# A change to a kernel

A Trainium2 kernel in raw Bass. Each change is traced through the code before it is run; then its result is given, and at the end why.

## The inputs

From the reference program:

~~~python
D_MODEL = 1024
BATCH = 1
SEQ = 1024
DEPTH = 2
CHUNK = 64
N_MIXERS = 2
POOL_WINDOWS = (2, 4, 8, 16)
N_POOL_GROUPS = len(POOL_WINDOWS)
POOL_GROUP = D_MODEL // N_POOL_GROUPS
N_HEADS = 8
HEAD_DIM = D_MODEL // N_HEADS
CONV_WIDTH = 4
D_FF = 4 * D_MODEL
RMS_EPS = 1e-6
PROJ_WIDTH = 4 * D_MODEL + 2 * N_HEADS
N_POOL_LAYERS = (DEPTH + 1) // 2
N_MLSTM_LAYERS = DEPTH // 2
kernel_name = "hybrid_pool_mlstm_sandwich_trunk"
_drawn_inputs = setup_inputs
def setup_inputs(seed: int = 0) -> dict:
    key = jax.random.key(seed)
    ks = jax.random.split(key, 20)
    nrm = jax.random.normal
    f32 = jnp.float32
    x = nrm(ks[0], (BATCH, SEQ, D_MODEL), f32)
    mix_pre_g = 1.0 + 0.02 * nrm(ks[1], (DEPTH, D_MODEL), f32)
    mix_post_g = 1.0 + 0.02 * nrm(ks[2], (DEPTH, D_MODEL), f32)
    ffn_pre_g = 1.0 + 0.02 * nrm(ks[3], (DEPTH, D_MODEL), f32)
    ffn_post_g = 1.0 + 0.02 * nrm(ks[4], (DEPTH, D_MODEL), f32)
    pool_w = nrm(ks[5], (N_POOL_LAYERS, N_POOL_GROUPS, POOL_GROUP, POOL_GROUP), f32) * POOL_GROUP ** -0.5
    pool_b = 0.02 * nrm(ks[6], (N_POOL_LAYERS, D_MODEL), f32)
    pool_scale = 1.0 + 0.1 * nrm(ks[7], (N_POOL_LAYERS, D_MODEL), f32)
    mlstm_w_in = nrm(ks[8], (N_MLSTM_LAYERS, D_MODEL, PROJ_WIDTH), f32) * D_MODEL ** -0.5
    mlstm_conv_w = nrm(ks[9], (N_MLSTM_LAYERS, CONV_WIDTH, 2 * D_MODEL), f32) * CONV_WIDTH ** -0.5
    mlstm_conv_b = 0.02 * nrm(ks[10], (N_MLSTM_LAYERS, 2 * D_MODEL), f32)
    mlstm_i_bias = 0.1 * nrm(ks[11], (N_MLSTM_LAYERS, N_HEADS), f32)
    mlstm_f_bias = (jnp.linspace(3.0, 6.0, N_HEADS, dtype=f32)[None, :]
                    + 0.1 * nrm(ks[12], (N_MLSTM_LAYERS, N_HEADS), f32))
    mlstm_head_norm_w = 1.0 + 0.02 * nrm(ks[13], (N_MLSTM_LAYERS, D_MODEL), f32)
    mlstm_w_out = nrm(ks[14], (N_MLSTM_LAYERS, D_MODEL, D_MODEL), f32) * D_MODEL ** -0.5
    mlp_w1 = nrm(ks[15], (DEPTH, D_MODEL, D_FF), f32) * D_MODEL ** -0.5
    mlp_w2 = nrm(ks[16], (DEPTH, D_FF, D_MODEL), f32) * D_FF ** -0.5
    return {"x": x, "mix_pre_g": mix_pre_g, "mix_post_g": mix_post_g,
            "ffn_pre_g": ffn_pre_g, "ffn_post_g": ffn_post_g,
            "pool_w": pool_w, "pool_b": pool_b, "pool_scale": pool_scale,
            "mlstm_w_in": mlstm_w_in, "mlstm_conv_w": mlstm_conv_w, "mlstm_conv_b": mlstm_conv_b,
            "mlstm_i_bias": mlstm_i_bias, "mlstm_f_bias": mlstm_f_bias,
            "mlstm_head_norm_w": mlstm_head_norm_w, "mlstm_w_out": mlstm_w_out,
            "mlp_w1": mlp_w1, "mlp_w2": mlp_w2}
def setup_inputs(seed=0):
    import zlib
    import numpy as np
    out = dict(_drawn_inputs(seed))
    spreads = {}
    factors = {'mix_post_g': 2.89,
     'ffn_pre_g': 9.132,
     'ffn_post_g': 8.855,
     'mlstm_conv_b': 8.0,
     'mlstm_i_bias': 64.0,
     'mlstm_head_norm_w': 26.815}
    for name, (base, spread) in spreads.items():
        noise = np.random.default_rng([zlib.crc32(name.encode()), seed]).standard_normal(out[name].shape)
        drawn = base * np.exp(spread * noise) if base else spread * noise
        out[name] = __import__('jax').numpy.asarray(drawn.astype(out[name].dtype))
    for name, factor in factors.items():
        out[name] = (out[name] * factor).astype(out[name].dtype)
    return out
~~~

## The kernel

This version passes the check below. Parts that the changes do not touch are left out, as marked.

~~~python
from contextlib import ExitStack
import numpy as np
import concourse.bass as bass
from concourse import mybir
ALU = mybir.AluOpType
ACT = mybir.ActivationFunctionType
F32 = mybir.dt.float32
F32R = mybir.dt.float32r
RADD = bass.bass_isa.ReduceOp.add
P = 128
D = 1024
SEQ = 1024
HALVES = 2
T = SEQ // HALVES
KT = D // P
D_FF = 4 * D
HEADS = 8
HEAD_DIM = D // HEADS
TAPS = 4
LC = 128
# ... lines 21 to 23 left out
HALO = 16
# ... lines 25 to 34 left out
PLAIN = 8
PAIRS = (F_TILES - PLAIN) // 2
# ... lines 37 to 45 left out
BANKS = 4
STEPS = HALVES * HEADS
A11, A12, A21, A22, S1, S2, S3, S4 = range(8)
PRODUCTS = ("P1", "P5", "P6", "P2", "P7", "P3", "P4")
# ... lines 50 to 56 stand in the diff
LAST_D = (4, 5, 6, 7, 0, 1, 2, 3)
FRONT = 3 * PLAIN
H_RING = 3
EARLY = 3
AHEAD = 4
# ... lines 62 to 67 stand in the diff
V_HEAD_NORM, V_GATE_B = 160, 168
VECS = 169
C_IDENT, C_MASK = 0, P
CONSTS = P + T
NW = len(WINDOWS)
B_SELF, B_NEXT, B_FIRST = 0, NW * P, NW * (P + HALO)
# ... lines 74 to 77 left out
def step_of(n):
    if n < NP * PAIRS:
        return SECOND_ORDER[n // PAIRS], n % PAIRS
    return "N1", n - NP * PAIRS
def plan():
    p = {"block": {}, "dram": [], "unit": [], "group": {}, "evac": [], "count": [],
         "row": [], "width": [], "end": [], "plain": {}, "pair": {}, "step": {}}
# ... lines 85 to 110 left out
        for half in range(HALVES):
# ... lines 112 to 163 left out
class OwnSteps:
    def __init__(self, engine, sem):
        self.engine, self.sem, self.n = engine, sem, 0
    def begin(self, ins):
        self.n += 1
        ins.then_inc(self.sem, 1)
# ... lines 170 to 174 left out
def build(nc, x_in, x_tokens, weights, w_first, w_second, vecs_in, consts_in, bands_in, out):
# ... lines 176 to 179 left out
    PLAIN_DONE, PAIR, STEP = plan_["plain"], plan_["pair"], plan_["step"]
# ... lines 181 to 183 left out
    with ExitStack() as ctx:
        def sb(name, shape, dt=F32):
            return ctx.enter_context(nc.sbuf_tensor(name, shape, dt))
        def psum(name, shape):
            return ctx.enter_context(nc.psum_tensor(name, shape, F32))
        def sem(name):
            return ctx.enter_context(nc.semaphore(name))
# ... lines 191 to 212 left out
        with ExitStack() as arena:
            def sb1(name, shape, dt=F32):
                return arena.enter_context(nc.sbuf_tensor(name, shape, dt))
# ... lines 216 to 220 left out
            with ExitStack() as top:
                for q in ("t1", "t3", "t2"):
                    XQ_HI[q] = top.enter_context(nc.sbuf_tensor(f"x{q}_hi", [P, 4, T], F32R))
                    XQ_LO[q] = top.enter_context(nc.sbuf_tensor(f"x{q}_lo", [P, 4, T], F32R))
                raw_odd = top.enter_context(nc.sbuf_tensor("raw_odd", [P, 2 * BLK], F32))
                sums = top.enter_context(nc.sbuf_tensor("sums", [P, 4, T], F32))
            with ExitStack() as front:
                hp_hi = front.enter_context(nc.sbuf_tensor("hp_hi", [P, PLAIN, T], F32R))
                hp_lo = front.enter_context(nc.sbuf_tensor("hp_lo", [P, PLAIN, T], F32R))
                y_part = front.enter_context(nc.sbuf_tensor("y_part", [P, KT, T], F32))
# ... lines 231 to 253 left out
            m_run = sb1("m_run", [HEADS, STEPS])
        with ExitStack() as arena:
            w2 = {}
            for q in (A11, A21, A22, A12):
# ... lines 258 to 265 stand in the diff
            x_last = arena.enter_context(nc.sbuf_tensor("x_last", [P, KT, T], F32))
        def XH(half, k):
            return XQ_HI[f"{k // 4 + 1}{half + 1}"][:, k % 4, :]
        def XL(half, k):
# ... lines 270 to 292 left out
        bank = [psum(f"bank{i}", [P, T]) for i in range(BANKS)]
        core = [psum(f"core{i}", [P, T]) for i in range(4)]
        eight = bank + core
# ... lines 296 to 317 left out
        lo_ready = sem("w_lo_ready")
# ... lines 319 to 348 left out
        w2_landed = {q: [sem(f"w2_landed{q}_{c}") for c in range(W2_CHUNKS)] for q in (A11, A21, A22, A12)}
# ... lines 350 to 355 left out
        w2_sums = sem("second_weight_sums_ready")
# ... lines 357 to 359 left out
        bank_done = sem("second_bank_done")
        y_copied = sem("y_copied")
        y_added = sem("y_added")
# ... lines 363 to 399 left out
        block = ctx.enter_context(nc.Block())
# ... lines 401 to 410 left out
        CHAIN = {key: n for n, (key, *_) in enumerate(CHAINS)}
        LAST_GROUP = {("pool", 1): ("pool", 1, 7), ("lstm", 0): ("out", 1, 7), ("lstm", 1): ("out", 3, 7)}
        NORM_POST = (0, 2, 4, 6, 8, 10, 12, 13)
        NORM_PRE = (1, 3, 5, 7, 9, 11)
# ... lines 415 to 422 stand in the diff
            return "pool", chain - 1
        def evacuated(eng, key):
            who, count = EVAC[GROUPS[key]]
# ... lines 426 to 428 left out
        def plain_bank(layer, m):
            q = (POOL_GROUPS if layer == 0 else POOL_GROUPS + LSTM_GROUPS) + m
            return bank[q % BANKS]
        def plain_of_bank(layer, b, half):
            return max(m for m in range((half + 1) * PLAIN) if plain_bank(layer, m) is bank[b])
        def second_bank(d):
# ... lines 435 to 449 stand in the diff
        def bank_complete(eng, layer, kind, at, of):
            products = list(SECOND_ORDER)
            before = layer * (2 * (KT - 1) + NP * 3)
            if kind != "N0":
                before += KT - 1 + 3 * (NP if kind == "N1" else products.index(kind))
            if at < of - 1:
                eng.wait_ge(bank_done, before + at + 1)
            elif kind == "N0":
                eng.wait_ge(group_done, PLAIN_DONE[layer, 2 * PLAIN - 1])
            else:
                n = STEPS2 - 1 if kind == "N1" else (products.index(kind) + 1) * PAIRS - 1
# ... lines 461 to 467 stand in the diff
            "residual": {2: (0,), 3: (1, 2), 4: (3,), 5: (4, 5), 6: (6,), 7: (7,)},
            "square": {3: (0, 1), 4: (2,), 5: (3, 4), 6: (5, 6), 7: (7,)},
            "add": {4: (0, 1), 5: (2,), 6: (3, 4), 7: (5, 6), 8: (7,)},
# ... lines 471 to 476 left out
        def lstm_slots(b):
            return {
                "post_square": {b: (0, 1), b + 1: (2, 3), b + 2: (4, 5), b + 3: (6, 7)},
                "post_add": {b + 1: (0, 1), b + 2: (2, 3), b + 3: (4, 5), b + 4: (6, 7)},
# ... lines 481 to 483 left out
                "add": {b + 10 + i: ks for i, ks in enumerate(SIX)},
                "root_pre": {b + 17: 1}, "recip_pre": {b + 18: 1},
                "normed": {b + 19 + i: (2 * i, 2 * i + 1) for i in range(4)},
                "high": {b + 20 + i: (2 * i, 2 * i + 1) for i in range(4)},
                "low": {b + 21 + i: (2 * i, 2 * i + 1) for i in range(4)},
# ... lines 489 to 497 stand in the diff
                         P3_AT + 6: (4,), P3_AT + 7: (5,), P3_AT + 9: (6,), P3_AT + 10: (7,)},
            "square": {P3_AT + 1: (0,), P3_AT + 2: (1,), P3_AT + 4: (2,), P3_AT + 5: (3,),
                       P3_AT + 7: (4,), P3_AT + 8: (5,), P3_AT + 10: (6,), P3_AT + 11: (7,)},
            "add": {P3_AT + 2: (0,), P3_AT + 3: (1,), P3_AT + 5: (2,), P3_AT + 6: (3,),
                    P3_AT + 8: (4,), P3_AT + 9: (5,), P3_AT + 11: (6,), N1_AT: (7,)},
            "root_pre": {N1_AT + 2: 1}, "recip_pre": {N1_AT + 2: 1},
            "normed": {N1_AT + 2: (0,), N1_AT + 3: (1, 2), N1_AT + 4: (3, 4), N1_AT + 5: (5, 6), N1_AT + 6: (7,)},
            "high": {N1_AT + 3: (0, 1), N1_AT + 4: (2, 3), N1_AT + 5: (4, 5), N1_AT + 6: (6,), N1_AT + 7: (7,)},
            "low": {N1_AT + 4: (0, 1), N1_AT + 5: (2, 3), N1_AT + 6: (4, 5), N1_AT + 7: (6, 7)},
        }
        @block.sync
        def _(sp):
            def split_done(u):
                sp.wait_ge(hi_ready, u + 1)
                sp.wait_ge(lo_ready, u + 1)
# ... lines 513 to 519 left out
            def pair_load(layer, i):
                if i == 1:
                    split_done(UNIT[BLOCK["first", layer, 1, PLAIN - 1]])
                elif i >= 2:
                    split_done(PAIR[layer, i - 2, "P4"][0])
# ... lines 525 to 534 left out
            def hidden_load(layer, n):
# ... lines 536 to 540 left out
                src = h_plain_dram[k] if kind == "N1" else h_pair_dram[k, :, H_ROW[kind], :]
                sp.dma_start(h_raw[:, at % H_RAW, :], src).then_inc(h_landed[at % H_RAW], 16)
            def second_weights(layer, q, c):
                s = slice(c * W2_PER, (c + 1) * W2_PER)
                sp.dma_start(w2[q][:, s, :], w_second[layer, q, :, s, :]).then_inc(w2_landed[q][c], 16)
            def mlp(layer):
# ... lines 547 to 554 left out
                split_done(PAIR[layer, PAIRS - 2, "P4"][0])
                sp.dma_start(raw_odd[:, :].rearrange("p (i t) -> p i t", i=AHEAD),
                             w_second[layer, A11, :, 0:AHEAD, :]).then_inc(early_landed, 16)
                pairs_stored(layer, H_RAW - 1)
                for n in range(H_RAW):
# ... lines 560 to 571 stand in the diff
                    if n == PAIRS - 2 - H_RAW:
                        pairs_stored(layer, PAIRS - 1)
                        sp.wait_ge(part_stored, 16 * (layer + 1))
                        sp.dma_start(y[0][:, :, :], y_part_dram).then_inc(part_landed, 16)
                    if n + H_RAW < STEPS2:
# ... lines 577 to 584 stand in the diff
                    if 0 <= m < PLAIN:
                        load(BLOCK["second", layer, 1, m])
            loads(0, POOL_BLOCKS)
            mlp(0)
# ... lines 589 to 591 left out
            sp.wait_ge(y_added, ADDS + ADD_END["P5"])
            sp.dma_start(x_last[:, :, :], x_scratch[1].rearrange("k p t -> p k t")).then_inc(x_last_landed, 16)
        @block.tensor
        def _(pe):
            def split_ready(n):
                pe.wait_ge(hi_ready, UNIT[n] + 1)
                pe.wait_ge(lo_ready, UNIT[n] + 1)
# ... lines 599 to 605 left out
            def sum_squares(n, tiles=range(KT), o=None, order=tuple(range(KT))):
                for k in tiles:
                    at = KT * FOREGROUND.index(n) + order.index(k)
                    pe.wait_ge(sq_ready, at + 1)
                    nc.tensor.matmul((o or core[3])[:, :], ones[:, :], (end_sq[:, k, :] if n == NORMS - 1 else squares[k]),
                                     start=(k == order[0]), stop=(k == order[-1])).then_inc(sq_summed, 1)
            def three_passes(g, row, cols_of, hi, lo, tiles, before=None, after=None):
                n, o = len(tiles), bank[g % BANKS][:, :]
# ... lines 614 to 675 left out
            def plain_first(layer, half):
# ... lines 677 to 679 left out
                for f in range(PLAIN):
# ... lines 681 to 685 left out
                    elif half:
                        pe.wait_ge(part_copied, layer * KT + bank.index(plain_bank(layer, m)) + 1)
# ... lines 688 to 704 left out
            def plain_second(layer):
                for k in range(PLAIN):
# ... lines 707 to 710 left out
                    for d in ds:
# ... lines 712 to 720 left out
                        ins = nc.tensor.matmul(o, b, hp_hi[:, k, :], start=False, stop=(k == PLAIN - 1), skip_group_check=True)
                        if d == ds[-1]:
                            ins.then_inc(group_done, 1)
                        elif k == PLAIN - 1:
                            ins.then_inc(bank_done, 1)
            def pairs_first(layer):
                for i in range(PAIRS):
                    n = layer * PAIRS + i
                    x, yb, z = pair_banks(i)
                    for name in PRODUCTS:
                        u, _ = PAIR[layer, i, name]
                        if i == 0 and name in ("P5", "P6", "P7", "P4"):
                            pe.wait_ge(t_ready, 4 * layer + {"P5": 1, "P7": 2, "P6": 3, "P4": 4}[name])
# ... lines 734 to 736 left out
                        if i == 1 and name == "P1":
                            pe.wait_ge(part_copied, (layer + 1) * KT)
                        if name == "P1" and i >= 2:
                            pe.wait_ge(c21_taken, n - 1)
                        if name == "P5" and i >= 2:
                            pe.wait_ge(c12_added, n - 1)
                        if name == "P2" and i >= 2:
                            pe.wait_ge(c11_added, n - 1)
                        if name == "P6":
                            pe.wait_ge(p1_copied, n + 1)
                        if name == "P3":
                            pe.wait_ge(p5_copied, n + 1)
                        if name == "P7":
                            pe.wait_ge(u2_copied, n + 1)
                        if name == "P4":
                            pe.wait_ge(c22_added, n + 1)
                        pe.wait_ge(hi_ready, u + 1)
                        pe.wait_ge(lo_ready, u + 1)
                        o = {"P1": x, "P6": x, "P7": x, "P4": x, "P5": yb, "P3": yb, "P2": z}[name][:, :]
                        fresh, final = name in ("P1", "P5", "P2"), name in ("P4", "P3", "P2")
                        xh, xl = XQ_HI[RIGHT[name]], XQ_LO[RIGHT[name]]
                        for k in range(4):
                            c = ROW[u] * T + k * P
                            a, b = w_hi[:, c:c + P], w_lo[:, c:c + P]
                            nc.tensor.matmul(o, a, xh[:, k, :], start=(fresh and k == 0), stop=False, skip_group_check=True)
                            nc.tensor.matmul(o, a, xl[:, k, :], start=False, stop=False, skip_group_check=True)
                            last = nc.tensor.matmul(o, b, xh[:, k, :], start=False, stop=(final and k == 3), skip_group_check=True)
                        last.then_inc(group_done, 1)
            def second_free(layer, kind, d):
                copies, adds = COPIES * layer, ADDS * layer
                if kind in ("P1", "P2"):
                    done = (layer + 1) * PAIRS - (kind == "P1")
                    pe.wait_ge(c11_added, done)
# ... lines 770 to 787 stand in the diff
                for n in range(STEPS2):
                    kind, k = step_of(n)
                    plain = kind == "N1"
                    u, _ = STEP[layer, n]
                    at = layer * STEPS2 + n
                    pe.wait_ge(hi_ready, u + 1)
                    pe.wait_ge(lo_ready, u + 1)
# ... lines 795 to 807 stand in the diff
                        nc.tensor.matmul(o[:, :], a, hl, start=False, stop=False, skip_group_check=True)
                        ins = nc.tensor.matmul(o[:, :], b, hh, start=False, stop=(final and last), skip_group_check=True)
                        if d == ds[-1]:
                            ins.then_inc(group_done, 1)
                        elif last:
                            ins.then_inc(bank_done, 1)
# ... lines 814 to 818 left out
            def turn_gates(half):
# ... lines 820 to 822 left out
                for c in range(CPH):
                    last = nc.tensor.transpose(core[3][:, c * P:(c + 1) * P], rows[:, c * LC:(c + 1) * LC], ident)
                last.then_inc(gate_cols, 1)
            def turn(j):
# ... lines 827 to 832 left out
                for c in range(CPH):
                    s = slice(c * LC, (c + 1) * LC)
                    nc.tensor.transpose(core[0][:, s], kT[:, s], ident)
                for c in range(CPH):
                    s = slice(c * LC, (c + 1) * LC)
                    nc.tensor.transpose(core[1][:, s], vT[:, s], ident)
# ... lines 839 to 870 left out
            def lstm():
                pe.wait_ge(vecs_in_s, 32)
                for j in range(STEPS + 1):
# ... lines 874 to 877 left out
                    if j < STEPS and j % HEADS == 0:
                        pe.wait_ge(hn_ready, CHAIN["mlp0", half] + 1)
                        if j == 0:
                            pe.wait_ge(y_added, ADD_END["P3"] + 1)
                        project(("gate", half), BLOCK["gate", half], half)
                    for t, work in enumerate((turn, updates, numerators, turn_back)):
                        if j == 0 and t < BANKS - 1:
                            pe.wait_ge(y_added, ADD_END["P3"] + t + 2)
                        if j == 0 and t == BANKS - 1:
                            pe.wait_ge(y_added, ADDS)
# ... lines 888 to 923 left out
            pe.wait_ge(y_added, 2 * ADDS)
# ... lines 925 to 942 left out
        def add_residual(eng, steps, chain, beside=None):
            (_, half), post, _, _ = CHAINS[chain]
            eng.wait_ge(rstd_ready, NORM_POST[chain] + 1)
            for k in range(KT):
# ... lines 947 to 958 left out
                eng.tensor_tensor(y[half][:, k, :], old, step_t[:, :], ALU.add).then_inc(xnew_ready, 1)
# ... lines 960 to 986 left out
        def _(act):
# ... lines 988 to 997 left out
            def root(n):
                src = tot
                if n in FOREGROUND:
                    act.wait_ge(sq_summed, KT * (FOREGROUND.index(n) + 1))
                    src = core[3] if n < NORMS - 1 else bank[0]
# ... lines 1003 to 1023 left out
                nc.scalar.activation(sq[:, k % 2, :], y[half][:, k, :], ACT.Square).then_inc(chain_sq, 1)
            def post_square(chain, k):
                if chain in (4, 5):
                    evacuated(act, ("out", 1 if chain == 4 else 3, k))
# ... lines 1028 to 1034 stand in the diff
                runs = CHAIN_RUNS.index(chain)
                for k in slots.get("post_square", {}).get(at, ()):
                    post_square(chain, k)
                if at in slots["root_post"]:
# ... lines 1039 to 1083 left out
            def plain(layer):
# ... lines 1085 to 1097 left out
            def pairs_first(layer):
# ... lines 1099 to 1108 left out
                for c in range(total):
# ... lines 1110 to 1113 left out
                    if name == "P1":
                        if i >= 2:
                            act.wait_ge(pair_stored[i % 2], 16 * (n // 2))
                        nc.scalar.copy(y[i % 2][:, H_ROW["P1"], :], x[:, :]).then_inc(p1_copied, 1)
                    if name == "P5":
                        nc.scalar.copy(y[i % 2][:, H_ROW["P3"], :], yb[:, :]).then_inc(p5_copied, 1)
# ... lines 1120 to 1141 left out
            def hidden_hi(layer, n):
# ... lines 1143 to 1147 left out
                elif n >= EARLY + H_RING:
                    act.wait_ge(group_done, STEP[layer, n - H_RING][1])
                elif n >= EARLY:
                    act.wait_ge(group_done, PAIR[layer, PAIRS - 1, "P4"][1])
                nc.scalar.copy(h_slot(n)[0], h_raw[:, at % H_RAW, :]).then_inc(h_hi_ready, 1)
            def second_hi(layer, n):
# ... lines 1154 to 1160 left out
                elif kind in SUM_OF:
                    act.wait_ge(w2_sums, sum_count(layer, SUM_OF[kind], i))
                else:
                    act.wait_ge(w2_landed[HELD[kind]][i // W2_PER], 16 * (layer + 1))
                act.wait_ge(group_done, BEFORE[u])
                nc.scalar.copy(w_hi[:, ROW[u] * T:(ROW[u] + 1) * T], second_weight(n)).then_inc(hi_ready, 1)
            def second_out(layer, n):
                kind, k = step_of(n)
                if kind in ("P6", "P7") and k == PAIRS - 1:
# ... lines 1170 to 1172 left out
                    for d in range(4):
                        bank_complete(act, layer, kind, d, 4)
                        nc.scalar.copy(y[1][:, d if kind == "P6" else 4 + d, :], bank[d][:, :]).then_inc(y_copied, 1)
# ... lines 1176 to 1203 left out
            def out_copy(g, k):
                n = GROUPS["out", g, k]
                act.wait_ge(group_done, COUNT[n])
                nc.scalar.copy(y[g // 2][:, k, :], bank[n % BANKS][:, :]).then_inc(evac_s["act"], 1)
            def value_copy(j):
# ... lines 1209 to 1211 left out
                nc.scalar.copy(vT[:, :], bank[GROUPS["head", j, 2] % BANKS][:, :]).then_inc(evac_s["act"], 1)
# ... lines 1213 to 1322 left out
            def by_tokens(j):
# ... lines 1324 to 1333 left out
                nc.scalar.copy(v_tok[:, :, 0:HEAD_DIM],
                               core[1][:, :].rearrange("p (c d) -> p c d", c=CPH)).then_inc(vtok_ready, 1)
# ... lines 1336 to 1430 left out
            for at, k in enumerate(LAST_D):
                act.wait_ge(y_added, ADDS + ADD_END["P3"] + at + 1)
# ... lines 1433 to 1438 left out
        def _(dve):
            steps = OwnSteps(dve, dve_own)
            norms = [0, 1, 13]
            def split_lo(n):
# ... lines 1443 to 1447 left out
                dve.tensor_tensor(w_lo[:, s], raw[:, (n % RAW) * BLK:(n % RAW + 1) * BLK],
                                  w_hi[:, s].bitcast(F32), ALU.subtract).then_inc(lo_ready, 1)
# ... lines 1450 to 1452 left out
            def token_bands(half):
# ... lines 1454 to 1459 left out
                for c in range(CPH):
# ... lines 1461 to 1463 left out
                    ins = dve.tensor_scalar(self_band[c], band_consts[:, B_SELF:B_NEXT], r, None, ALU.mult)
                    if i == 0:
                        steps.finish(ins)
                        ins = dve.tensor_scalar(
# ... lines 1468 to 1470 left out
                    ins.then_inc(bands_ready, 1)
            def pooled_low(half, k):
                at = KT * half + k
                dve.wait_ge(pooled_hi, at + 1)
                dve.scalar_tensor_tensor(out=XL(half, k), in0=core[at % 3][:, :],
                                         scalar=vecs[:, V_MIX_PRE + k:V_MIX_PRE + k + 1],
                                         in1=XH(half, k).bitcast(F32),
                                         op0=ALU.mult, op1=ALU.subtract).then_inc(pooled_ready, 1)
            def take_out(half, n0, g0, first):
                for b in range(OUT_BLOCKS):
                    split_lo(n0 + b + 1)
                    for d in range(2):
# ... lines 1483 to 1488 left out
                        dve.tensor_tensor(y[half][:, k, :], bank[g % BANKS][:, :], y[half][:, k, :],
                                          ALU.add).then_inc(evac_s["dve"], 1)
            def chain_total(k, m):
# ... lines 1492 to 1496 left out
                dve.tensor_tensor(acc[:, :], sq[:, 0, :] if k == 1 else acc[:, :], sq[:, k % 2, :],
                                  ALU.add).then_inc(chain_sum, 1)
# ... lines 1499 to 1501 left out
            def chain_residual(chain, k):
# ... lines 1503 to 1507 left out
                dve.tensor_tensor(y[half][:, k, :], xold[:, at % 2, :], step_t[:, :], ALU.add).then_inc(xnew_ready, 1)
# ... lines 1509 to 1514 left out
            def chain_low(chain, k):
# ... lines 1516 to 1519 left out
                dve.tensor_tensor(XL(half, k), y[half][:, k, :], XH(half, k).bitcast(F32),
                                  ALU.subtract).then_inc(chain_lo, 1)
# ... lines 1522 to 1548 left out
            def pair_sums(layer, i, which):
# ... lines 1550 to 1554 left out
                if which == 0:
                    if n:
                        dve.wait_ge(lo_ready, PAIR[n // PAIRS if i else layer - 1, (i - 1) % PAIRS, "P3"][0] + 1)
                    dve.tensor_tensor(s[S1], a[A21], a[A22], ALU.add).then_inc(sums_ready, 1)
                    dve.wait_ge(sums_ready, 4 * n + 1)
                    dve.tensor_tensor(s[S2], s[S1], a[A11], ALU.subtract).then_inc(sums_ready, 1)
                else:
                    dve.tensor_tensor(s[S3], a[A11], a[A21], ALU.subtract).then_inc(sums_ready, 1)
                    dve.wait_ge(sums_ready, 4 * n + 2)
                    dve.tensor_tensor(s[S4], a[A12], s[S2], ALU.subtract).then_inc(sums_ready, 1)
            def pair_lo(layer, c):
# ... lines 1566 to 1573 left out
                dve.tensor_tensor(w_lo[:, s], of, w_hi[:, s].bitcast(F32), ALU.subtract).then_inc(lo_ready, 1)
            def input_sum(layer, which):
                if which == 0:
                    dve.wait_ge(hn_ready, CHAIN["pool" if layer == 0 else "lstm", 1] + 1)
                    ins = dve.tensor_tensor(quad(0, 0), quad(1, 0), quad(0, 0), ALU.subtract)
                elif which == 1:
                    ins = dve.tensor_tensor(quad(1, 0), quad(1, 1), quad(1, 0), ALU.subtract)
                elif which == 2:
                    ins = dve.tensor_tensor(quad(1, 1), quad(1, 1), quad(0, 0), ALU.subtract)
                else:
                    ins = dve.tensor_tensor(quad(0, 1), quad(0, 1), quad(1, 1), ALU.subtract)
                ins.then_inc(t_sum, 1)
                dve.wait_ge(t_sum, 4 * layer + which + 1)
            def input_low(layer, which):
# ... lines 1588 to 1590 left out
                dve.tensor_tensor(whole(XQ_LO[name]), src, whole(XQ_HI[name]).bitcast(F32),
                                  ALU.subtract).then_inc(t_ready, 1)
            def plain_low(layer, f):
                dve.wait_ge(hp_hi_ready, layer * PLAIN + f + 1)
                dve.tensor_tensor(hp_lo[:, f, :], h_plain[:, f % 2, :], hp_hi[:, f, :].bitcast(F32),
                                  ALU.subtract).then_inc(hp_ready, 1)
            def plain(layer):
# ... lines 1598 to 1616 left out
            def hidden_sums(layer, i):
# ... lines 1618 to 1620 left out
                dve.tensor_tensor(h[:, H_ROW["P5"], :], h[:, H12, :], h[:, H_ROW["P1"], :], ALU.subtract).then_inc(h_sums, 1)
                dve.tensor_tensor(h[:, H_ROW["P7"], :], h[:, H_ROW["P3"], :], h[:, H12, :], ALU.subtract).then_inc(h_sums, 1)
                dve.wait_ge(h_sums, 4 * n + 1)
                dve.tensor_tensor(h[:, H_ROW["P6"], :], h[:, H_ROW["P3"], :], h[:, H_ROW["P5"], :], ALU.subtract).then_inc(h_sums, 1)
                dve.wait_ge(h_sums, 4 * n + 3)
                dve.tensor_tensor(h[:, H_ROW["P4"], :], h[:, H_ROW["P2"], :], h[:, H_ROW["P6"], :], ALU.subtract).then_inc(h_sums, 1)
            def pairs_first(layer):
# ... lines 1628 to 1631 left out
                for c in range(total):
# ... lines 1633 to 1638 left out
                    if name == "P2":
                        dve.wait_ge(p1_copied, n + 1)
                        r = h[:, H_ROW["P1"], :]
                        dve.tensor_tensor(r, z[:, :], r, ALU.add).then_inc(c11_added, 1)
                    if name == "P7":
                        dve.wait_ge(p5_copied, n + 1)
                        r = h[:, H_ROW["P3"], :]
                        dve.tensor_tensor(r, x[:, :], r, ALU.add).then_inc(c22_added, 1)
                    if name == "P3":
                        dve.wait_ge(u2_copied, n + 1)
                        r = h[:, H12, :]
                        dve.tensor_tensor(r, yb[:, :], r, ALU.add).then_inc(c12_added, 1)
                    if name == "P6" and i + 1 < PAIRS:
                        pair_sums(layer, i + 1, 0)
                    if name == "P2" and i + 1 < PAIRS:
# ... lines 1654 to 1660 left out
                    if name == "P5" and i:
                        hidden_sums(layer, i - 1)
                hidden_sums(layer, PAIRS - 1)
            def hidden_lo(layer, n):
# ... lines 1665 to 1667 left out
                dve.tensor_tensor(lo, h_raw[:, at % H_RAW, :], hi.bitcast(F32), ALU.subtract).then_inc(h_lo_ready, 1)
            def second_sum(layer, n):
                if n >= STEPS2:
                    return
                kind, i = step_of(n)
# ... lines 1673 to 1692 stand in the diff
                ins.then_inc(w2_sums, 1)
            def second_lo(layer, n):
                kind, i = step_of(n)
                u, _ = STEP[layer, n]
                if kind == "N1":
                    split_lo(BLOCK["second", layer, 1, i])
                    return
                dve.wait_ge(hi_ready, u + 1)
                if kind in SUM_OF:
                    dve.wait_ge(w2_sums, sum_count(layer, SUM_OF[kind], i))
                s = slice(ROW[u] * T, (ROW[u] + 1) * T)
# ... lines 1704 to 1724 stand in the diff
            def second(layer):
                for n in range(EARLY, STEPS2):
                    if n == N1_AT + 1:
                        second_add(layer, n - 2)
                    if n >= AHEAD:
                        second_lo(layer, n)
                    if n < N1_AT:
# ... lines 1732 to 1737 left out
            def gates(half):
# ... lines 1739 to 1741 left out
                o = bank[g % BANKS]
                bi = V_GATE_B
                fr = GATE_ROW_F
                dve.tensor_scalar(t[1], o[fr:fr + HEADS, :], vecs[fr:fr + HEADS, bi:bi + 1], None,
                                  ALU.add).then_inc(gate_z, 1)
                steps.finish(dve.tensor_scalar(t[0], o[0:HEADS, :], vecs[0:HEADS, bi:bi + 1], None, ALU.add))
                dve.wait_ge(gate_z, half + 1)
                dve.sem_inc(evac_s["dve"], 1)
            def gate_chain(half, between):
                t = [y[half][0:HEADS, i, :] for i in range(8)]
                dve.wait_ge(gate_l, half + 1)
                steps.finish(dve.scalar_tensor_tensor(out=t[4], in0=t[1], scalar=0.0, in1=t[4],
                                                      op0=ALU.min, op1=ALU.subtract))
                for c in range(CPH):
                    s = slice(c * LC, (c + 1) * LC)
                    ins = dve.tensor_tensor_scan(t[2][:, s], zrow[:, :], t[4][:, s], 0.0, ALU.add, ALU.add)
# ... lines 1758 to 1760 left out
                for c in range(CPH):
# ... lines 1762 to 1768 left out
                    ins = dve.tensor_scalar(t[6][:, s], t[0][:, s], t[3][:, e - 1:e], None, ALU.subtract)
                steps.finish(ins)
                dve.tensor_tensor(t[7], t[2], t[3], ALU.add).then_inc(gate_args, 1)
# ... lines 1772 to 1777 left out
            def gate_columns(half):
                dve.wait_ge(gate_cols, half + 1)
                dve.tensor_copy(cols[:, half, :, :].rearrange("p c r -> p (c r)"), core[3][:, :]).then_inc(gate_cols_ready, 1)
            def conv(j, t):
# ... lines 1782 to 1787 left out
                for i in range(TAPS - 1):
                    lag = TAPS - 1 - i
                    w = vecs[:, V_CONV_W + i * 2 * HEADS + tile:V_CONV_W + i * 2 * HEADS + tile + 1]
                    ins = dve.scalar_tensor_tensor(out=dst, in0=src[:, HALO - lag:HALO + T - lag], scalar=w, in1=dst,
# ... lines 1792 to 1794 left out
                ins.then_inc(conv_ready, 1)
# ... lines 1796 to 1816 left out
            def denominators(j):
# ... lines 1818 to 1821 left out
                for b in range(2):
                    den = core[2 + b][:, 0:2 * (HEAD_DIM + 1)].rearrange("p (c w) -> p c w", c=2)[:, :, HEAD_DIM:HEAD_DIM + 1]
                    ins = dve.tensor_copy(small[:, 1, 2 * b:2 * b + 2].rearrange("p (c o) -> p c o", o=1), den)
# ... lines 1825 to 1831 left out
            def normalize(j):
# ... lines 1833 to 1835 left out
                for c in range(CPH):
                    o = (c % 2) * (HEAD_DIM + 1)
                    ins = dve.tensor_scalar(hnorm[:, c * LC:(c + 1) * LC], core[2 + c // 2][:, o:o + HEAD_DIM],
                                            small[:, 7, c:c + 1], None, ALU.mult)
                ins.then_inc(hnorm_ready, 1)
            def gate_head(j):
# ... lines 1842 to 1849 left out
                dve.tensor_tensor(hid_lo[:, j % FT, :], relu_sq[:, :], hid_hi[:, j % FT, :].bitcast(F32),
                                  ALU.subtract).then_inc(hid_ready, 1)
            def rows_for(j):
                dve.wait_ge(bcast_landed[j % 2], 32 * (j // 2 + 1))
                dve.tensor_tensor(mx_b[:, j % 2, :], mask, mx_b[:, j % 2, :], ALU.subtract).then_inc(mm_ready, 1)
# ... lines 1855 to 1873 left out
            def lstm():
                dve.wait_ge(group_done, STEP[0, STEPS2 - 1][1])
# ... lines 1876 to 1943 left out
            for k in range(KT + 1):
                if k < KT:
                    normed(dve, y[0][:, k, :], y[0][:, k, :], V_FFN_PRE + k).then_inc(hn0_part, 1)
                if k:
                    dve.wait_ge(hn0_hi, k)
                    dve.wait_ge(hn0_part, k)
                    dve.tensor_tensor(XL(0, k - 1), y[0][:, k - 1, :],
                                      XH(0, k - 1).bitcast(F32), ALU.subtract).then_inc(hn0_tiles, 1)
# ... lines 1952 to 2020 left out
~~~

## The check

Each version is built for the chip and then run in the instruction-level simulator with its race detector on. The run must end, and the outputs must be finite and agree with the reference within bounds. A version can fail by a data race, a semaphore race, a deadlock, NaN or inf, wrong values, a read of memory that it has not written, or a refusal by the build. The simulator fills memory that was never written with NaN and refuses most reads of bytes that still belong to an earlier tile.

## Change 1, to the kernel above

~~~diff
--- before.py
+++ after.py
@@ -50,7 +50,7 @@
 NP = len(PRODUCTS)
 LEFT = dict(P1=A11, P2=A12, P3=S4, P4=A22, P5=S1, P6=S2, P7=S3)
 RIGHT = dict(P1="11", P2="21", P3="22", P4="t4", P5="t1", P6="t2", P7="t3")
-SECOND_ORDER = ("P1", "P2", "P6", "P7", "P4", "P5", "P3")
+SECOND_ORDER = ("P1", "P2", "P4", "P6", "P7", "P5", "P3")
 H_ROW = dict(P1=0, P5=1, P6=2, P2=3, P7=4, P3=5, P4=6)
 H12 = 7
 STEPS2 = NP * PAIRS + PLAIN
@@ -62,6 +62,9 @@
 H_RAW = 4
 W2_CHUNKS = 4
 W2_PER = PAIRS // W2_CHUNKS
+W2_LOADS = {1: (A11, 2), 4: (A11, 3), 7: (A12, 0), 9: (A12, 1), 12: (A12, 2), 15: (A12, 3),
+            17: (A22, 0), 18: (A21, 0), 20: (A22, 1), 21: (A21, 1), 23: (A22, 2), 24: (A21, 2),
+            26: (A22, 3), 27: (A21, 3), 29: (A11, 0)}
 V_MIX_PRE, V_MIX_POST, V_FFN_PRE, V_FFN_POST = 0, 16, 32, 48
 V_POOL_B, V_POOL_S = 64, 72
 V_CONV_W, V_CONV_B = 80, 144
@@ -258,8 +261,7 @@
                 w2[q] = arena.enter_context(nc.sbuf_tensor(f"w2_{q}", [P, PAIRS, T], F32))
             h_hi = arena.enter_context(nc.sbuf_tensor("h_hi", [P, H_RING, T], F32R))
             h_lo = arena.enter_context(nc.sbuf_tensor("h_lo", [P, H_RING, T], F32R))
-            w2_sum = arena.enter_context(nc.sbuf_tensor("w2_sum", [P, 2, T], F32))
-            arena.enter_context(nc.sbuf_tensor("not_used", [P, 8 * T], F32))
+            arena.enter_context(nc.sbuf_tensor("not_used", [P, 10 * T], F32))
             h_raw = arena.enter_context(nc.sbuf_tensor("h_raw", [P, H_RAW, T], F32))
         with ExitStack() as arena:
             end_sq = arena.enter_context(nc.sbuf_tensor("end_sq", [P, KT, T], F32))
@@ -415,8 +417,8 @@
         NORMS = 14
         FOREGROUND = (0, 1, 2, 13)
         BACKGROUND = 3
-        COPIES, ADDS = 8, 28
-        ADD_END = {"P1": 4, "P2": 8, "P4": 12, "P5": 16, "P3": 20}
+        COPIES, ADDS = 8, 32
+        ADD_END = {"P1": 4, "P2": 8, "P4": 12, "P7": 16, "P5": 20, "P3": 24}
         def by(chain):
             if chain in (0, len(CHAINS) - 1):
                 return "act", int(chain > 0)
@@ -435,15 +437,13 @@
             return eight[(d + 4) % KT]
         def pair_banks(i):
             return core[0:3] if i % 2 else bank[0:3]
-        SUM_ORDER = ("P2", "P6", "P7", "P4")
-        SUM_OF = {"P6": "P6", "P7": "P7", "P5": "P2", "P3": "P4"}
-        HELD = {"P1": A11, "P2": A12, "P6": A11, "P4": A22, "P5": A21, "P3": A12}
+        SUM_ORDER = ("P4", "P6", "P7", "P5")
+        SUM_OF = {"P6": "P6", "P7": "P7", "P5": "P4", "P3": "P5"}
+        HELD = {"P1": A11, "P2": A12, "P4": A22, "P6": A11, "P7": A22, "P5": A21, "P3": A12}
         def sum_count(layer, kind, i):
             return (layer * len(SUM_ORDER) + SUM_ORDER.index(kind)) * PAIRS + i + 1
         def second_weight(n):
             kind, i = step_of(n)
-            if kind == "P7":
-                return w2_sum[:, i % 2, :]
             if n < AHEAD:
                 return raw_odd[:, n * T:(n + 1) * T]
             return w2[HELD[kind]][:, i, :]
@@ -461,7 +461,7 @@
                 eng.wait_ge(group_done, STEP[layer, n][1])
         CHAIN_RUNS = (1, 2, 3, 4, 5, 6)
         CHAIN_SUMS = {1: 0, 2: 1, 3: 3, 4: 5, 5: 7, 6: 9}
-        P4_AT, P5_AT, P3_AT, N1_AT = (SECOND_ORDER.index("P4") * PAIRS, SECOND_ORDER.index("P5") * PAIRS,
+        P7_AT, P5_AT, P3_AT, N1_AT = (SECOND_ORDER.index("P7") * PAIRS, SECOND_ORDER.index("P5") * PAIRS,
                                       SECOND_ORDER.index("P3") * PAIRS, NP * PAIRS)
         FIRST_SLOTS = {
             "root_post": {1: 1}, "recip_post": {2: 1},
@@ -489,9 +489,9 @@
             }
         LSTM_SLOTS = {3: lstm_slots(5), 4: lstm_slots(HEAD_BLOCKS * (HEADS + 1) + 1)}
         SECOND_SLOTS = {
-            "post_square": {P4_AT + 2: (0,), P4_AT + 3: (1,), P4_AT + 4: (2,), P4_AT + 5: (3,),
+            "post_square": {P7_AT + 2: (0,), P7_AT + 3: (1,), P7_AT + 4: (2,), P7_AT + 5: (3,),
                             P5_AT + 4: (4,), P5_AT + 5: (5,), P5_AT + 6: (6,), P5_AT + 7: (7,)},
-            "post_add": {P4_AT + 3: (0,), P4_AT + 4: (1,), P4_AT + 5: (2,), P4_AT + 6: (3,),
+            "post_add": {P7_AT + 3: (0,), P7_AT + 4: (1,), P7_AT + 5: (2,), P7_AT + 6: (3,),
                          P5_AT + 5: (4,), P5_AT + 6: (5,), P5_AT + 7: (6,), P5_AT + 8: (7,)},
             "root_post": {P5_AT + 11: 1}, "recip_post": {P5_AT + 11: 1},
             "residual": {P3_AT: (0,), P3_AT + 1: (1,), P3_AT + 3: (2,), P3_AT + 4: (3,),
@@ -560,12 +560,7 @@
                     hidden_load(layer, n)
                 pair_store(layer, PAIRS - 2)
                 sp.wait_ge(group_done, PAIR[layer, PAIRS - 1, "P4"][1])
-                chunks = [(A11, 1), (A11, 2), (A11, 3), (A11, 0)] + [(A12, c) for c in range(W2_CHUNKS)]
-                for c in range(W2_CHUNKS):
-                    chunks += [(A21, c), (A22, c)]
-                for q, c in chunks[:3]:
-                    second_weights(layer, q, c)
-                chunks = chunks[3:]
+                second_weights(layer, A11, 1)
                 for s in range(2):
                     sp.wait_ge(plain_stored[s], 16 * (layer + 1) * PLAIN // 2)
                 for n in range(STEPS2):
@@ -577,8 +572,8 @@
                         hidden_load(layer, n + H_RAW)
                     if n == 3:
                         pair_store(layer, PAIRS - 1)
-                    if n % 3 < 2 and chunks:
-                        second_weights(layer, *chunks.pop(0))
+                    if n in W2_LOADS:
+                        second_weights(layer, *W2_LOADS[n])
                     m = n + 4 - N1_AT
                     if m == 0:
                         split_done(PAIR[layer, PAIRS - 1, "P4"][0])
@@ -770,18 +765,19 @@
                     pe.wait_ge(c12_added, done)
                     pe.wait_ge(c21_taken, done)
                     pe.wait_ge(plain_taken, (layer + 1) * HALVES * PLAIN)
+                elif kind == "P4":
+                    pe.wait_ge(y_added, adds + ADD_END["P1"] + d + 1)
                 elif kind == "P6":
                     pe.wait_ge(y_added, adds + d + 1)
                 elif kind == "P7":
                     pe.wait_ge(y_copied, copies + d + 1)
-                elif kind == "P4":
-                    pe.wait_ge(y_copied, copies + 4 + d + 1)
                 elif kind == "P5":
-                    pe.wait_ge(y_added, adds + ADD_END["P1"] + d + 1)
+                    pe.wait_ge(y_added, adds + ADD_END["P2"] + d + 1)
                 elif kind == "P3":
-                    pe.wait_ge(y_added, adds + ADD_END["P4"] + d + 1)
+                    pe.wait_ge(y_added, adds + ADD_END["P7"] + d + 1)
                 elif d >= 4:
-                    pe.wait_ge(y_added, adds + ADD_END["P2"] + d - 4 + 1)
+                    pe.wait_ge(y_copied, copies + d + 1)
+                    pe.wait_ge(y_added, adds + ADD_END["P4"] + d - 4 + 1)
                 else:
                     pe.wait_ge(y_added, adds + ADD_END["P5"] + d + 1)
             def second(layer):
@@ -795,13 +791,13 @@
                     pe.wait_ge(h_lo_ready, at + 1)
                     first, last = k == 0, k == (PLAIN if plain else PAIRS) - 1
                     ds = LAST_D if plain else range(4)
-                    fresh = kind in ("N1", "P1", "P2", "P5")
-                    final = kind in ("N1", "P4", "P2", "P3")
+                    fresh = kind in ("N1", "P1", "P2", "P4", "P5")
+                    final = kind in ("N1", "P2", "P4", "P7", "P3")
                     hh, hl = h_slot(n)
                     for d in ds:
                         if first:
                             second_free(layer, kind, d)
-                        o = second_bank(d) if plain else (bank if kind in ("P1", "P6", "P7", "P4") else core)[d]
+                        o = second_bank(d) if plain else (bank if kind in ("P1", "P6", "P7") else core)[d]
                         c = ROW[u] * T + d * P
                         a, b = w_hi[:, c:c + P], w_lo[:, c:c + P]
                         nc.tensor.matmul(o[:, :], a, hh, start=(fresh and first), stop=False, skip_group_check=True)
@@ -1028,7 +1024,7 @@
                 elif chain == 3:
                     act.wait_ge(y_added, ADDS)
                 else:
-                    act.wait_ge(y_added, ADDS * (chain == 6) + ADD_END["P2" if k < 4 else "P4"])
+                    act.wait_ge(y_added, ADDS * (chain == 6) + ADD_END["P2" if k < 4 else "P7"])
                 chain_square(chain, k, CHAIN_SUMS[chain])
             def chain_slot(chain, slots, at):
                 (_, half), _, pre, _ = CHAINS[chain]
@@ -1673,20 +1669,19 @@
                 if kind not in SUM_ORDER:
                     return
                 a11, a12, a21, a22 = (w2[q][:, i, :] for q in (A11, A12, A21, A22))
-                if kind == "P2":
+                if kind == "P4":
                     dve.wait_ge(w2_landed[A21][i // W2_PER], 16 * (layer + 1))
                     dve.wait_ge(w2_landed[A22][i // W2_PER], 16 * (layer + 1))
                     ins = dve.tensor_tensor(a21, a21, a22, ALU.add)
                 elif kind == "P6":
                     dve.wait_ge(w2_landed[A11][i // W2_PER], 16 * (layer + 1))
-                    dve.wait_ge(w2_sums, sum_count(layer, "P2", i))
+                    dve.wait_ge(w2_sums, sum_count(layer, "P4", i))
                     dve.wait_ge(lo_ready, STEP[layer, i][0] + 1)
                     ins = dve.tensor_tensor(a11, a21, a11, ALU.subtract)
                 elif kind == "P7":
                     dve.wait_ge(w2_sums, sum_count(layer, "P6", i))
-                    if i >= 2:
-                        dve.wait_ge(lo_ready, STEP[layer, n - 2][0] + 1)
-                    ins = dve.tensor_tensor(w2_sum[:, i % 2, :], a22, a11, ALU.subtract)
+                    dve.wait_ge(lo_ready, STEP[layer, SECOND_ORDER.index("P4") * PAIRS + i][0] + 1)
+                    ins = dve.tensor_tensor(a22, a22, a11, ALU.subtract)
                 else:
                     dve.wait_ge(lo_ready, STEP[layer, PAIRS + i][0] + 1)
                     ins = dve.tensor_tensor(a12, a12, a11, ALU.subtract)
@@ -1704,21 +1699,23 @@
                 dve.tensor_tensor(w_lo[:, s], second_weight(n), w_hi[:, s].bitcast(F32), ALU.subtract).then_inc(lo_ready, 1)
             def second_add(layer, n):
                 kind, k = step_of(n)
-                if k != (PLAIN if kind == "N1" else PAIRS) - 1 or kind in ("P6", "P7"):
+                if k != (PLAIN if kind == "N1" else PAIRS) - 1 or kind == "P6":
                     return
                 if kind == "N1":
                     for at, d in enumerate(LAST_D):
                         bank_complete(dve, layer, kind, at, KT)
                         dve.tensor_tensor(y[1][:, d, :], second_bank(d)[:, :], y[1][:, d, :], ALU.add).then_inc(y_added, 1)
                     return
-                half, r = {"P1": (0, 0), "P2": (0, 0), "P4": (0, 4), "P5": (1, 4), "P3": (1, 0)}[kind]
+                half, r = {"P1": (0, 0), "P2": (0, 0), "P4": (0, 4), "P7": (0, 4), "P5": (1, 4), "P3": (1, 0)}[kind]
                 if kind == "P1":
                     dve.wait_ge(part_landed, 16 * (layer + 1))
                 if kind == "P2":
                     dve.wait_ge(y_added, ADDS * layer + ADD_END["P1"])
+                if kind == "P7":
+                    dve.wait_ge(y_added, ADDS * layer + ADD_END["P4"])
                 if kind in ("P5", "P3"):
                     dve.wait_ge(y_copied, COPIES * (layer + 1))
-                o = core if kind in ("P2", "P5", "P3") else bank
+                o = core if kind in ("P2", "P4", "P5", "P3") else bank
                 for d in range(4):
                     bank_complete(dve, layer, kind, d, 4)
                     dve.tensor_tensor(y[half][:, r + d, :], o[d][:, :], y[half][:, r + d, :], ALU.add).then_inc(y_added, 1)
~~~

### Trace

1. Hunks in order.
   - `SECOND_ORDER` becomes P1, P2, P4, P6, P7, P5, P3.
   - `W2_LOADS` is a new schedule of `second_weights` DMAs.
   - `w2_sum` (2·T) goes and `not_used` grows from 8·T to 10·T.
   - `ADDS` goes from 28 to 32, and `ADD_END` gains P7.
   - `SUM_ORDER`, `SUM_OF`, `HELD` and `second_weight` are remapped.
   - `P4_AT` becomes `P7_AT` in the slots.
   - SP issues one chunk before its loop and the rest from the table.
   - `second_free`, `fresh`, `final` and the bank choice change, so P4 moves to `core`.
   - `post_square` waits on P7.
   - `second_sum` writes S3 into `a22`.
   - `second_add` also handles P7.

2. Numbers. F_TILES is 4096/128 = 32, so PAIRS = 12, W2_PER = 3, T = 512. The steps are P1 0–11, P2 12–23, P4 24–35, P6 36–47, P7 48–59, P5 60–71, P3 72–83, N1 84–91. `P7_AT` = 48, which equals the old `P4_AT`, so the slots keep their positions. Space: 2T + 8T = 10T, so `h_raw` keeps its address.

3. Is the arithmetic intact? The P4 sum gives a21 := A21 + A22 = S1. The P6 sum gives a11 := S1 − A11 = S2. The P7 sum gives a22 := A22 − S2 = A11 − A21 = S3. The P5 sum gives a12 := A12 − S2 = S4. `HELD` reads P6 from A11, P7 from A22, P5 from A21 and P3 from A12, as `LEFT` demands. `SUM_OF` names P4 for P5 and P5 for P3, which are the sums that made those operands.

4. Does writing S3 over `a22` hit a live reader? Step 24+i of P4 reads `a22` in `second_hi` and `second_lo`. The sum waits `lo_ready` for `STEP[layer, 24+i]`, and that `lo_ready` follows `dve.wait_ge(hi_ready, u + 1)`, so both reads are over. The other reader is S1's sum. P7's sum waits for `sum_count(layer, "P6", i)`, and P6's sum waited for P4's. The a11 overwrite waits on step i of P1, and the a12 overwrite on step 12+i of P2. All four write hazards are covered.

5. Are all 16 chunks loaded? A11,1 comes before the loop. The table holds A11 2, 3, 0, then A12 0–3, A22 0–3 and A21 0–3: 15 entries, 16 in all. P1 steps 0–3 read `raw_odd`, so A11 chunk 0 is first wanted by the P6 sum at 36. That sum waits `w2_landed[A11][0]`, and SP issues the chunk at 29.

6. Can a late load deadlock? At its step n, SP first issues `hidden_load(n+4)`, which reuses the raw slot of step n. Step 6 needs A11,2 issued at SP 1, step 9 needs A11,3 at 4, and step 12 needs A12,0 at 7. Steps 15, 18 and 21 have loads at 9, 12 and 15. Steps 24, 27, 30 and 33 have A22/A21 at 17/18, 20/21, 23/24 and 26/27. Each load is five or more steps ahead. The old P7 sum for n waited on `lo_ready` of n−2, so the sum can lead by at most two, which leaves four. The full ACT and DVE loop bodies are left out, but `for n in range(EARLY, STEPS2)` with `second_lo(layer, n)` shows no longer lead on DVE. No cycle appears in the printed lines.

7. PSUM accumulation. `bank` holds P1, then P6 and P7 on top: U2, then U3. `core` holds P2 fresh, P4 fresh, then P5 fresh with P3 on top. `fresh` lists P1, P2, P4, P5 and N1; `final` lists P2, P4, P7, P3 and N1. Each accumulation opens and closes once. Old C21 was U3 with P4 accumulated; now P4 and U3 are added separately to `y[0]` rows 4–7, which is the same sum.

8. Reuse waits, layer 0.
   - P4 at d = 0 waits y_added 5, the first P2 add.
   - P5 waits 9, the first P4 add.
   - P3 waits 17, the first P5 add, since P7 takes 13–16.
   - N1 at d = 0 waits 21, the first P3 add.
   - N1 at d = 4 waits y_copied 5 and y_added 13, the P7 copy and P7 add of bank 0.
   - P7 at d = 0 waits y_copied 1, the P6 copy.
   - The total is 24 + 8 = 32, matching `ADDS`.

   The new tight pair P2→P4 on `core` has the form that P5→P3 has. `bank_done` indices come from `SECOND_ORDER` itself and stay in step.

9. SBUF order in `y`. P4's adds follow P1's `part_landed` wait. P7's adds wait y_added 12, so P4's writes have landed. P5 and P3 wait for all eight copies. `post_square` for k ≥ 4 waits 16, and its slot 64 lies after step 59, so the squares see complete rows. The rows k < 4 need only P2, count 8.

10. Do two engines now read one bank at once? After P7, `second_out` runs `nc.scalar.copy(y[1]...bank[d])` and `second_add` reads `o[d]` = `bank[d]`. Both follow the same `bank_complete`, and neither waits for the other. Lines 1170–1172 are left out, but they are unchanged, and the DVE side prints no `y_copied` wait for P7. The Trainium skill, in its PSUM page, says that a ScalarE read and a VectorE read of one bank and quadrant in the same cycle raise a collision on the chip. So this is a real hazard on silicon. As a memory hazard it has no writer: both reads come after the last matmul, and the next writer, N1 at d ≥ 4, waits for both. It fails the check only if the simulator counts two reads as a bank conflict, which no printed line settles.

11. `x_last` is loaded after y_added 32+20, over a11's tail and a21's head. P5's matmuls finished before those adds, which closes a21. The last a11 readers are the P5 sums, queued on the strictly FIFO VectorE ahead of the P5 adds, whose increments SP waits for. `ADD_END["P5"]` = 20 still means the P5 adds, so the load comes late enough.

12. Weighing. Values, counts, loads and write hazards all close. The riskiest new access is the doubled read of `bank[d]` after P7. Against the next write it is closed by `pe.wait_ge(y_copied, copies + d + 1)` together with `pe.wait_ge(y_added, adds + ADD_END["P4"] + d - 4 + 1)`. Only a checker that treats read against read as a bank conflict would stop it. The forecast is a pass, with B as the main alternative.

Verdict before the run: it passes the check (chance of passing: 62 in 100).

### Result

The version failed with a data race.

~~~text
PsumBankConflict: PSUM bank conflict (core 0): DVE READ(bank0) and the earlier Activation READ(bank0) both use PSUM bank 0, partitions 0-31, and nothing orders them: the earlier instruction is Activation instruction #559 and engine DVE is only synchronized with Activation instructions through #558.
Prior Instruction I-13205 : ACT TensorCopy wait:S[second_bank_done]>=20 out=[dt.float32@y1_set+2048:[[4096, 128], [1, 512]]] in=[dt.float32@bank0_set:[[512, 128], [1, 512]]]  update:S[y_copied]++1
Current Instruction I-17448 : DVE TensorTensor wait:S[second_bank_done]>=20 out=[dt.float32@y0_set+2048:[[4096, 128], [1, 512]]] in=[dt.float32@bank0_set:[[512, 128], [1, 512]], dt.float32@y0_set+2048:[[4096, 128], [1, 512]]] op=AluOpType.add  update:S[y_added]++1
~~~

## Trying a fix

Step 10 found it: `second_add` now reads `bank0` for P7 beside `second_out`'s copy, instructions I-17448 and I-13205, both after `second_bank_done` 20. DVE must await that copy, `y_copied` COPIES * layer + 4 + d + 1, per bank; P6 has no add and P4 uses `core`.

~~~diff
--- before.py
+++ after.py
@@ -1719,4 +1719,6 @@
                 for d in range(4):
                     bank_complete(dve, layer, kind, d, 4)
+                    if kind == "P7":
+                        dve.wait_ge(y_copied, COPIES * layer + 4 + d + 1)
                     dve.tensor_tensor(y[half][:, r + d, :], o[d][:, :], y[half][:, r + d, :], ALU.add).then_inc(y_added, 1)
             def second(layer):
~~~

Each layer makes four P6 copies and then four P7 copies, so count 4 + d + 1 names the P7 copy of `bank[d]`, and every add now follows its copy. No count or space changes. The new risk is a cycle, if ScalarE needs later VectorE work before its copies; those loop bodies are left out, but P5's adds already wait for all eight copies. A hidden second fault remains possible, though a pass is likely. Chance of passing: 83 in 100.

The patched version passed the check.

The run confirms that ordering VectorE's P7 add of each `bank[d]` after ScalarE's copy of it removes the conflict and that the check finishes; the patched version was not run on a chip. The patch cures the fault: the two reads of one bank can no longer overlap. The forecast's worry about a cycle rested on left-out loop bodies, and the run met no deadlock.

## Why change 1 failed

Two engines that read one PSUM bank and quadrant need an order between them even when neither writes. The PSUM page of the Trainium skill counts reads against reads: at the same time they raise `PSUM_COLLISION`, and colliding readers mostly get wrong data. Before the change `second_add` returned early for P7, and P4's matmuls waited for `y_copied, copies + 4 + d + 1`, so VectorE read each bank only after ScalarE's copy.

The trace in hindsight. Step 10 found the pair and the missing order, and rightly called it "a real hazard on silicon". Its condition, "only if the simulator counts two reads as a bank conflict", holds as well: the message shows that the simulator does count them.

The error is the forecast of a pass in step 12, which gave that hazard too little weight: the N1 waits that it quotes do order the next writer, as it says, but they do not order the two readers. In step 8, P4's reuse of `core` at d = 0 waits y_added 5, which holds: `ADD_END["P1"]` + 0 + 1. The run of the patched version showed no second fault.

To carry over. When a change gives a second engine a read of a PSUM bank that another engine already drains, look for an order between the two reads wherever they share a quadrant, either a direct wait or one through a third engine; a shared wait on the matmul does not order them, and the later writer's waits do not help.
